# A change to a kernel

A Trainium2 kernel in Tile. Each change is traced through the code before it is run; then its result is given, and at the end why.

## The inputs

From the reference program:

~~~python
D_MODEL = 1024
BATCH = 1
SEQ = 256
DEPTH = 2
GRID_W = 64
CTX_LEN = 256
HEAD_DIM = 64
A_HEADS = 4
A_KV_HEADS = 2
A_BLOCK = 128
A_WINDOW = 128
ROPE_BASE = 10000.0
SSD_HEADS = 8
SSD_HEAD_DIM = 64
SSD_INNER = SSD_HEADS * SSD_HEAD_DIM
SSD_GROUPS = 2
SSD_STATE = 64
SSD_CONV = 5
SSD_CHUNK = 128
SSD_CONV_DIM = SSD_INNER + 2 * SSD_GROUPS * SSD_STATE
NA_HEADS = 4
NA_WIN_ROWS = 8
NA_WIN_COLS = 16
A_WIDTH = A_HEADS * HEAD_DIM
NA_WIDTH = NA_HEADS * HEAD_DIM
D_MIX = A_WIDTH + SSD_INNER + NA_WIDTH
A_IN = (A_HEADS + 2 * A_KV_HEADS) * HEAD_DIM
SSD_IN = SSD_INNER + SSD_CONV_DIM + 2 * SSD_HEADS
NA_IN = 3 * NA_WIDTH
N_IN = A_IN + SSD_IN + NA_IN
MOE_GROUPS = 4
MOE_EXPERTS = 8
MOE_TOPK = 2
D_EXPERT = 256
N_MOD = 6
RMS_EPS = 1e-6
NEG_INF = -1e30
kernel_name = 'hybrid_parallel_heads_diffusion_trunk'
F32 = jnp.float32
~~~

The reference program's inputs, by name, type and shape:

~~~text
x: float32 [1, 256, 1024]
c: float32 [1, 1024]
ctx: float32 [1, 256, 1024]
c_ctx: float32 [1024]
w_mod: float32 [2, 1024, 6144]
b_mod: float32 [2, 6144]
g_mix: float32 [2, 1024]
w_in: float32 [2, 1024, 2576]
attn_sink: float32 [2, 4]
ssd_conv_w: float32 [2, 5, 768]
ssd_conv_b: float32 [2, 768]
ssd_dt_bias: float32 [2, 2, 8]
ssd_a_log: float32 [2, 2, 8]
ssd_d: float32 [2, 8]
ssd_norm_g: float32 [2, 512]
na_rpb: float32 [2, 4, 15, 31]
w_out: float32 [2, 1024, 1024]
g_ffn: float32 [2, 1024]
w_router_group: float32 [2, 1024, 4]
b_router_group: float32 [2, 4]
w_router_expert: float32 [2, 1024, 32]
b_router_expert: float32 [2, 32]
w_exp_gate: float32 [2, 4, 8, 1024, 256]
w_exp_up: float32 [2, 4, 8, 1024, 256]
w_exp_down: float32 [2, 4, 8, 256, 1024]
g_final: float32 [1024]
~~~

## The kernel

This version passes the check below. Parts that the changes do not touch are left out, as marked.

~~~python
from contextlib import ExitStack
import concourse.bass as bass
import concourse.tile as tile
from concourse import mybir
from concourse._compat import with_exitstack
F32 = mybir.dt.float32
FR = mybir.dt.float32r
BF = mybir.dt.bfloat16
I32 = mybir.dt.int32
AF = mybir.ActivationFunctionType
ALU = mybir.AluOpType
AX = mybir.AxisListType
PSUM = bass.MemoryType.PSUM
DRAM = bass.MemoryType.DRAM
P = 128
D = 1024
KD = 8
EPS = 1e-6
BIGIDX = float(1 << 20)
SLOTS = 64
NEXP = 32
def _columns(*widths):
    out, n = {}, 0
    for name, w in widths:
        out[name] = (n, w)
        n += w
    return out, n
_CCOLS, NCC = _columns(("ident", 128), ("iota", 128), ("iota16", 16), ("w4", 4), ("w8", 8), ("hlc", 12))
_MCOLS, NMC = _columns(("triLE", 128), ("triGE", 128), ("sf", 128), ("sb", 128), ("ones", 128), ("cos", 256),
                       ("sin", 256))
@with_exitstack
def backbone(ctx: ExitStack, tc, I, out, dbg=None):
    nc = tc.nc
    V, S, G, T = nc.vector, nc.scalar, nc.gpsimd, nc.tensor
    def dump(name, ap):
        if dbg is not None and name in dbg:
            nc.scalar.dma_start(dbg[name], ap)
    per = ctx.enter_context(tc.tile_pool(name="per", bufs=1))
    ring = ctx.enter_context(tc.tile_pool(name="ring", bufs=1))
    o1 = ctx.enter_context(tc.tile_pool(name="o1", bufs=1))
    psum = ctx.enter_context(tc.tile_pool(name="psum", bufs=1, space=PSUM))
    dram = ctx.enter_context(tc.tile_pool(name="dram", bufs=1, space=DRAM))
    BANKS = {"mm": 2, "sp": 2, "tp": 1, "ys": 1, "sd": 1, "mod": 1}
    def ps(tag, shape=(P, 512)):
        return psum.tile(list(shape), F32, tag=tag, name=tag, bufs=BANKS[tag])
    NRING = 3
    NRING2 = (11, 12)
    def unit(src):
        n = src.shape[-1]
        t = ring.tile([P, 2048], F32, tag="w", name="w", bufs=NRING)
        nc.sync.dma_start(t[:, :n], src)
        return t
    def bcast_row(tile_, src, eng=nc.scalar):
        eng.dma_start(tile_, bass.AP(tensor=src.tensor, offset=src.offset, ap=[[0, P]] + list(src.ap)[-1:]))
    X = per.tile([P, 4, D], F32, name="X")
    cst = per.tile([P, NCC], F32, name="cst")
    onesb = per.tile([P, P], BF, name="onesb")
    sbb = per.tile([P, P], BF, name="sbb")
    gmx = per.tile([P, 2, 2, KD], F32, name="gmx")
    ssx = per.tile([P, 4, 2], F32, name="ssx")
    nhalf = per.tile([P, 4], F32, name="nhalf")
    V.memset(nhalf, -0.5)
    V.memset(onesb, 1.0)
    def C(name):
        o, n = _CCOLS[name]
        return cst[:, o:o + n]
    ident = C("ident")
    modrow = dram.tile([2, 2, 4, D], F32, name="modrow")
    h2d = dram.tile([512, D], F32, name="h2d")
    MD = {}
    def mod_setup(pool):
        cc = pool.tile([P, KD, 32], F32, name="cc")
        bm = pool.tile([24, 512], F32, name="bm")
        cin = pool.tile([P, 3, KD, 2], F32, name="cin")
# ... lines 75 to 79 left out
        nc.scalar.dma_start(gmx, I["gmix"])
        V.memset(cc, 0.0)
        V.tensor_scalar_mul(cin[:, 1], cin[:, 0], 0.5)
        S.activation(cin[:, 2], cin[:, 1], AF.Tanh)
        V.scalar_tensor_tensor(cc[:, :, 0:2], cin[:, 2], 1.0, cin[:, 1], op0=ALU.add, op1=ALU.mult)
        MD.update(cc=cc, bm=bm, pool=pool)
    mcols = {}
    def mod_gen(l, q, load):
        p = ps("mod")
        for k in range(KD):
            for h in range(2):
                w = load(I["wmod"][l, q, k, h], k % 2)
                for g in range(4):
                    T.matmul(p[32 * g:32 * g + 32, h * 256:(h + 1) * 256], MD["cc"][:, k, :], w[:, g * 256:(g + 1) * 256],
                             start=(k == 0 and h == 0), stop=False)
                if (k, h) != (KD - 1, 1):
                    yield
        for g in range(4):
            r = l * 12 + q * 4 + g
            T.matmul(p[32 * g:32 * g + 32, :], ident[0:24, r:r + 1].to_broadcast([24, 32]), MD["bm"],
                     start=False, stop=True)
        msb = MD["pool"].tile([P, 512], F32, tag="msb", name="msb", bufs=1)
        V.tensor_copy(msb, p)
        mc = per.tile([P, 2, KD, 2], F32, name=f"mc{l}{q}")
        p = ps("mod", (P, 4, 4, 32))
        for c in range(4):
            T.transpose(p[:, c].rearrange("p g r -> p (g r)"), msb[:, c * P:(c + 1) * P], ident)
        for g in range(4):
            V.tensor_copy(mc[:, g // 2, (g % 2) * 4:(g % 2) * 4 + 4, :], p[:, :, g, 0:2])
        if q != 1:
            ac = per.tile([P, KD, 2], F32, name=f"ac{l}{q}")
            V.scalar_tensor_tensor(ac, mc[:, 1 if q == 0 else 0], 1.0,
                                   gmx[:, q // 2, l, :, None].to_broadcast([P, KD, 2]), op0=ALU.add, op1=ALU.mult)
            mcols[l, q // 2, "a"] = ac
        if q != 2:
            mcols[l, q, "b"] = mc[:, q]
        if q > 0:
            for g in range(4):
                dst = modrow[l, :, 2 * q + g // 2 - 2, (g % 2) * 512:(g % 2) * 512 + 512]
                nc.scalar.dma_start(dst, msb[32 * g:32 * g + 2])
        yield
    def chain(*gens):
        for g in gens:
            yield from g
    def row(l, j, m, tile_):
        bcast_row(tile_, modrow[l, j, m - 2], nc.sync)
    def rstd_of(pool, ss, n, cnt):
        ms = pool.tile([P, cnt], F32, tag="ms", name="ms")
        rs = pool.tile([P, cnt], F32, tag="rs", name="rs")
        V.tensor_scalar(ms, ss, 1.0 / n, EPS, op0=ALU.mult, op1=ALU.add)
        G.tensor_tensor(rs, ms, nhalf[:, 0:cnt], op=ALU.pow)
        return rs
    ncopy = [0]
    def pcopy(dst, src):
        ncopy[0] += 1
        if ncopy[0] % 2:
            S.copy(dst, src)
        else:
            V.tensor_copy(dst, src)
    def squares(t, hv):
        S.activation(ps("sp"), X[:, t, hv * 512:(hv + 1) * 512], AF.Square, accum_out=ssx[:, t, hv:hv + 1])
    def wunit(l, u):
        if (l, u) in pre:
            return pre.pop((l, u))
        return unit(I["win"][l, u])
    pre = {}
    def mixers(l, mods, first_mods):
        need_ctx = l == 0
        NTK = 512
        nq = NTK if need_ctx else 256
        with ExitStack() as es:
            big = es.enter_context(tc.tile_pool(name=f"abig{l}", bufs=1))
            tp = es.enter_context(tc.tile_pool(name=f"atmp{l}", bufs=1))
            sm = es.enter_context(tc.tile_pool(name=f"asm{l}", bufs=6))
            if l == 0:
                mod_setup(tp)
            cstm = big.tile([P, NMC], F32, name="cstm")
            identb = big.tile([P, P], BF, name="identb")
            mb = big.tile([P, 2, P], BF, name="mb")
# ... lines 159 to 161 left out
            def M_(name):
                o, n = _MCOLS[name]
                return cstm[:, o:o + n]
# ... lines 165 to 167 left out
            def s2(shape, name):
                return tp.tile([P] + shape, F32, tag="s2", name=name, bufs=6)
            def t4(shape, name):
                return tp.tile([P] + shape, F32, tag="t4", name=name, bufs=4)
            def t2(shape, name):
                return tp.tile([P] + shape, F32, tag="t2", name=name, bufs=5)
            xh = big.tile([P, KD, NTK], FR, name="xh")
            xl = big.tile([P, KD, NTK], FR, name="xl")
            late = l == 0
            def modulate(ks, s, x_, eng=V):
                seg = slice(s * 256, (s + 1) * 256)
                V.tensor_copy(xh[:, ks, seg], x_)
                eng.tensor_tensor(xl[:, ks, seg], x_, xh[:, ks, seg].bitcast(F32), op=ALU.subtract)
            def normalised(ts, xn):
                s1 = sm.tile([P, 4], F32, tag="ss", name="s1")
                n = len(ts)
                V.tensor_tensor(s1[:, 0:n], ssx[:, ts[0]:ts[0] + n, 0], ssx[:, ts[0]:ts[0] + n, 1], op=ALU.add)
                rs = rstd_of(sm, s1[:, 0:n], D, n)
                for i, t in enumerate(ts):
                    if n == 4 and t == 2:
                        S.activation(xn[i], X[:, t, :], AF.Copy, scale=rs[:, i:i + 1])
                    else:
                        V.tensor_scalar_mul(xn[i], X[:, t, :], rs[:, i:i + 1])
            def transposed(k2, s, xn):
                p = ps(("sp", ("ys", "sd")[s])[k2 % 2], (P, 2, 256))
                for kk in range(2):
                    for i in range(2):
                        k = k2 * 2 + kk
                        T.transpose(p[:, kk, i * P:(i + 1) * P], xn[i][:, k * P:(k + 1) * P], ident)
                return p
            def split(w, n, eng=V):
                wh = tp.tile([P, 1024], FR, tag="wh", name="wh", bufs=2)[:, :n]
                wl = tp.tile([P, 1024], FR, tag="wl", name="wl", bufs=2)[:, :n]
                S.copy(wh, w)
                eng.tensor_tensor(wl, w, wh.bitcast(F32), op=ALU.subtract)
                return wh, wl
            class Tiles:
                def __init__(self, order):
                    self.order, self.w, self.ahead = list(order), {}, None
                    self.fetch()
                def fetch(self):
                    if not self.order:
                        self.ahead = None
                        return
                    u, ti = self.order.pop(0)
                    if u not in self.w:
                        self.w = {u: wunit(l, u)}
                    self.ahead = split(self.w[u][:, ti * 1024:(ti + 1) * 1024], 1024,
                                       G if l == 1 and (u, ti) == (0, 0) else V)
                def next(self):
                    wh, wl = (a.rearrange("p (k m) -> p k m", k=KD) for a in self.ahead)
                    self.fetch()
                    p = ps("mm")
                    for k in range(KD):
                        T.matmul(p, wh[:, k], xh[:, k], start=(k == 0), stop=False)
                        T.matmul(p, wh[:, k], xl[:, k], start=False, stop=False)
                        T.matmul(p, wl[:, k], xh[:, k], start=False, stop=(k == KD - 1))
                    return p
            def first_tiles():
                return Tiles((u, i) for u in range(3) for i in range(2))
            if late:
                xf = o1.tile([P, KD, NTK], F32, tag="oT", name="xf")
# ... lines 230 to 239 left out
                for k in range(KD):
                    for s in range(2):
                        seg = slice(s * 256, (s + 1) * 256)
                        if s:
                            S.activation(xf[:, k, seg], xf[:, k, seg], AF.Identity, bias=bc[:, k, s:s + 1],
                                         scale=ac[:, k, s:s + 1])
                        else:
                            V.tensor_scalar(xf[:, k, seg], xf[:, k, seg], ac[:, k, s:s + 1], bc[:, k, s:s + 1],
                                            op0=ALU.mult, op1=ALU.add)
                        modulate(slice(k, k + 1), s, xf[:, k:k + 1, seg])
                tl = first_tiles()
            else:
                tl = first_tiles()
                xn = o1.tile([P, 4, D], F32, tag="oT", name="xn")
                normalised(range(4), [xn[:, t] for t in range(4)])
                ac, bc = mcols[l, 0, "a"], mcols[l, 0, "b"]
                for k2 in range(4):
                    for s in range(2):
                        p = transposed(k2, s, [xn[:, 2 * s], xn[:, 2 * s + 1]])
                        x_ = s2([2, 256], "xf")
                        for kk in range(2):
                            k = 2 * k2 + kk
                            if s and kk:
                                V.tensor_scalar(x_[:, kk], p[:, kk], ac[:, k, s:s + 1], bc[:, k, s:s + 1],
                                                op0=ALU.mult, op1=ALU.add)
                            else:
                                S.activation(x_[:, kk], p[:, kk], AF.Identity, bias=bc[:, k, s:s + 1],
                                             scale=ac[:, k, s:s + 1])
                        modulate(slice(2 * k2, 2 * k2 + 2), s, x_, V if s else G)
            cw = big.tile([P, 6, 5], F32, name="cw")
            cb = big.tile([P, 6], F32, name="cb")
            dcol = big.tile([P, 4], F32, name="dcol")
            gcol = big.tile([P, 4], F32, name="gcol")
            dtb = big.tile([P, 16], F32, name="dtb")
            alg = big.tile([P, 16], F32, name="alg")
            snk = big.tile([P, 4], F32, name="snk")
# ... lines 276 to 286 left out
            def wN(ws, n, outs):
                def part(i):
                    w = ws[i // 2][:, (i % 2) * 2 * n:(i % 2 + 1) * 2 * n]
                    return [a.rearrange("p (k m) -> p k m", k=2) for a in split(w, 2 * n)]
                ahead = part(0)
                for i in range(4):
                    wh, wl = ahead
                    if i < 3:
                        ahead = part(i + 1)
                    for t, p in enumerate(outs):
                        tok = slice(t * P, (t + 1) * P)
                        for k2 in range(2):
                            k = 2 * i + k2
                            T.matmul(p[:, :n], xh[:, k, tok], wh[:, k2], start=(k == 0), stop=False)
                            T.matmul(p[:, :n], xh[:, k, tok], wl[:, k2], start=False, stop=False)
                            T.matmul(p[:, :n], xl[:, k, tok], wh[:, k2], start=False, stop=(k == KD - 1))
            xc = big.tile([P, 6, NTK], F32, name="xc")
            for ct in range(6):
                ns = 1 if (ct == 5 and not need_ctx) else 2
                n = 256 * ns
                p = tl.next()
# ... lines 308 to 322 left out
            vt = big.tile([P, 4, 384], F32, name="vt")
            dt = big.tile([P, 4, 16], F32, name="dt")
            wn = [wunit(l, 3), wunit(l, 4)]
            u0 = big.tile([P, 4, 16], F32, name="u0")
            outs = [ps("mm"), ps("mm"), ps("sp"), ps("sp")]
# ... lines 328 to 332 left out
            ab = sm.tile([P, 4, 16], F32, tag="sp0", name="ab", bufs=1)
            ee = sm.tile([P, 4, 16], F32, tag="sp1", name="ee", bufs=1)
            e2 = sm.tile([P, 4, 16], F32, tag="sp2", name="e2", bufs=1)
            q = sm.tile([P, 4, 16], F32, tag="sp3", name="q", bufs=1)
# ... lines 337 to 348 left out
            av = big.tile([P, 4, 16], F32, name="av")
            V.tensor_tensor(av, dt, alg[:, None, :].to_broadcast([P, 4, 16]), op=ALU.mult)
            dump(f"dt{l}", dt)
            p = ps("sd")
# ... lines 353 to 355 left out
            wd = big.tile([P, 2, 4, 8], F32, name="wd")
            tot = big.tile([P, 4, 2, 4], F32, name="tot")
            S.activation(wd, p[:, 0:64].rearrange("p (d t h) -> p d t h", d=2, t=4), AF.Exp)
            V.tensor_tensor(wd, wd, dt.rearrange("p t (d h) -> p d t h", d=2), op=ALU.mult)
            pt = p[:, 64:128].rearrange("p (t d g h) -> p t d g h", t=4, d=2, g=2)
            for g in range(2):
                S.activation(tot[64 * g:64 * g + 64], pt[64 * g:64 * g + 64, :, :, g, :], AF.Exp)
            xnat = big.tile([P, 4, 512], F32, name="xnat")
            Bn = big.tile([P, 4, P], F32, name="Bn")
            for t in range(4):
                p = ps("sd", (P, 4, P))
                for ct in range(4):
                    T.transpose(p[:, ct, :], xc[:, ct, t * P:(t + 1) * P], ident)
                pcopy(xnat[:, t, :], p.rearrange("p c n -> p (c n)"))
            pB = ps("sd", (P, 4, P))
# ... lines 371 to 374 left out
            def state(t, d):
                xd = s2([8, 64], "xd")
                for g in range(2):
                    V.tensor_tensor(xd[:, 4 * g:4 * g + 4], xnat[:, t].rearrange("p (c g n) -> p g c n", c=4, g=2)[:, g],
                                    wd[:, d, t, 4 * g:4 * g + 4, None].to_broadcast([P, 4, 64]), op=ALU.mult)
                p = ps("sd")
                for g in range(2):
                    T.matmul(p[64 * g:64 * g + 64, 0:256], Bn[:, t, 64 * g:64 * g + 64],
                             xd[:, 4 * g:4 * g + 4, :].rearrange("p h n -> p (h n)"), start=True, stop=True)
                return p[:, 0:256].rearrange("p (h n) -> p h n", h=4)
            prev = {}
            def advance(st0, t, d, st, name):
                o = big.tile([P, 4, 64], F32, name=name)
                V.tensor_tensor(o, st0, tot[:, t, d, :, None].to_broadcast([P, 4, 64]), op=ALU.mult)
                V.tensor_tensor(o, o, st, op=ALU.add)
                return o
            cf = big.tile([P, 4, 64], F32, name="cf")
            V.tensor_copy(cf, state(2, 0))
            cbk = big.tile([P, 4, 64], F32, name="cbk")
# ... lines 394 to 400 left out
            oT = o1.tile([P, 8, 512], F32, tag="oT", name="oT")
            def ssd_chunk(t):
                tok = slice(t * P, (t + 1) * P)
                M = {}
# ... lines 405 to 414 left out
                    p = ps("sd", (P, 4, P))
# ... lines 416 to 422 left out
                for g in range(2):
                    rows = slice(64 * g, 64 * g + 64)
                    p = ps("sd", (P, 4, P))
                    T.matmul(p, sf, M[g][:, 0], start=True, stop=False)
                    T.matmul(p, sb, M[g][:, 1], start=False, stop=True)
                    E = s2([4, P], "E")
# ... lines 429 to 435 left out
                    pc = ps("sd")
# ... lines 437 to 440 left out
                psY = ps("ys", (P, 4, P))
# ... lines 442 to 454 left out
            def silu_half(dst, p, n):
                zh = s2([512], "zh")
                S.activation(zh[:, :n], p[:, :n], AF.Copy, scale=0.5)
                th = s2([512], "zt")
                S.activation(th[:, :n], p[:, :n], AF.Tanh, scale=0.5)
                V.scalar_tensor_tensor(dst, th[:, :n], 1.0, zh[:, :n], op0=ALU.add, op1=ALU.mult)
            def z_tile(i, p):
                silu_half(oT[:, 2 + i, :], p, NTK)
            def natural(u, post):
                ws = [wunit(l, u), wunit(l, u + 1)]
                outs = [ps("mm"), ps("mm")]
# ... lines 466 to 469 left out
                    tr = ps("tp", (P, 4, P))
# ... lines 471 to 475 left out
            def z_post(y, p):
                silu_half(y, p, 512)
                return [oT[:, 2:6, :]]
            def q_post(y, p):
                S.activation(y, p, AF.Copy, scale=0.125)
                return [oT[:, 0:2, :], oT[:, 6:8, :]]
            def ssd_gate(s):
                seg = slice(s * 256, (s + 1) * 256)
                pn = ps("sd")
# ... lines 485 to 496 left out
                pb = ps("sd")
# ... lines 498 to 500 left out
                for ct in range(4):
                    V.scalar_tensor_tensor(oT[:, 2 + ct, seg], oT[:, 2 + ct, seg], gcol[:, ct:ct + 1], pb[:, 0:256],
                                           op0=ALU.mult, op1=ALU.mult)
            def rope(x_):
                sh = s2([256], "sh")
                V.stream_shuffle(sh, x_, [i ^ 16 for i in range(32)])
                V.tensor_tensor(sh, sh, M_("sin"), op=ALU.mult)
                V.tensor_tensor(x_, x_, M_("cos"), op=ALU.mult)
                V.tensor_tensor(x_, x_, sh, op=ALU.add)
            def attn_pair(kT, seg, voff, oidx, sinks=None, wmask=False, bias=None):
# ... lines 511 to 513 left out
                PT = [t4([4, 256], "PT") for _ in range(2)]
                for qb in range(2):
# ... lines 516 to 519 left out
                        sp = ps("sp")
# ... lines 521 to 523 left out
                    for hf in range(2):
# ... lines 525 to 530 left out
                        mx = sm.tile([P, 1], F32, tag="mx", name="mx")
# ... lines 532 to 537 left out
                        l_ = sm.tile([P, 1], F32, tag="l", name="l_")
                        S.activation(pr[:, :n], sp[:, :n], AF.Exp, bias=mx, accum_out=l_)
                        if sinks is not None:
                            es_ = sm.tile([P, 1], F32, tag="es", name="es_")
# ... lines 542 to 545 left out
                        tr = ps("tp", (P, 4, P))
# ... lines 547 to 549 left out
                po = ps("tp")
# ... lines 551 to 555 left out
            kA = big.tile([P, NTK], F32, name="kA")
            kN = big.tile([P, 2, NTK], F32, name="kN")
# ... lines 558 to 560 left out
            def attn_A(i):
                attn_pair(kA, 0, (0, 64), i, sinks=(i, 2 + i), wmask=True)
                if need_ctx:
                    attn_pair(kA, 1, (0, 64), i, sinks=(i, 2 + i))
            def attn_N(i):
                nb = []
                for hf in range(2):
                    b_ = t2([2, 256], "nb")
                    nc.scalar.dma_start(b_, I["nab"][l, 2 * i + hf])
                    nb.append(b_)
                vo = (128 + 128 * i, 128 + 128 * i + 64)
                attn_pair(kN[:, i], 0, vo, 6 + i, bias=nb)
                if need_ctx:
                    attn_pair(kN[:, i], 1, vo, 6 + i)
            def q_tile(i, p):
                S.activation(oT[:, i, :], p, AF.Copy, scale=0.125)
            if need_ctx:
                tl = Tiles([(5, 0), (5, 1), (6, 0), (6, 1), (7, 0), (7, 1), (8, 0), (8, 1), (9, 0), (9, 1), (10, 0)])
                def tile_():
                    p = tl.next()
                    mods(3)
                    return p
# ... lines 583 to 618 left out
    def projection_and_experts(l, oT):
        nt = 4 if l == 0 else 2
        nj = 2 if l == 0 else 1
        with ExitStack() as es:
            big = es.enter_context(tc.tile_pool(name=f"bbig{l}", bufs=1))
            tmp = es.enter_context(tc.tile_pool(name=f"btmp{l}", bufs=1))
            sm = es.enter_context(tc.tile_pool(name=f"bsm{l}", bufs=2))
            rt = es.enter_context(tc.tile_pool(name=f"brt{l}", bufs=1))
            ring2 = es.enter_context(tc.tile_pool(name=f"ring2{l}", bufs=1))
            def t4(shape, name, dtype=F32):
                return tmp.tile([P] + shape, dtype, tag="t4", name=name, bufs=4)
            def ab(name):
                return tmp.tile([P, D], F32, tag="ab", name=name, bufs=4)
            cnt = [0]
            def eunit(src, rest=False):
                c = cnt[0]
                cnt[0] += 1
                if not rest and (c < NRING or 4 <= c < 90 and (89 - c) % (NRING + NRING2[l]) < NRING):
                    return unit(src)
                t = ring2.tile([P, 2048], F32, tag="w2", name="w2", bufs=NRING2[l])
                nc.sync.dma_start(t, src)
                return t
            wo = [eunit(I["wout"][l, i]).rearrange("p (k n) -> p k n", k=4) for i in range(4)]
            gr = []
            for j in range(nj):
                g_ = big.tile([P, D], F32, tag="gr", name="gr", bufs=nj)
                row(l, j, 2, g_)
                gr.append(g_)
            wr = big.tile([P, KD, 36], F32, name="wr")
            nc.sync.dma_start(wr, I["wr"][l])
            br = big.tile([P, 36], F32, name="br")
            bcast_row(br, I["br"][l], nc.sync)
            iotk = big.tile([P, nt * P], F32, name="iotk")
# ... lines 652 to 657 left out
            for j in range(0 if on_pe else nj):
                a_, b_ = ab("a2"), ab("b2")
                row(l, j, 4, a_)
                row(l, j, 3, b_)
                V.scalar_tensor_tensor(a_, a_, 1.0, gf, op0=ALU.add, op1=ALU.mult)
                a2.append(a_)
                b2.append(b_)
            wra, lb = [], []
            for j in range(nj):
                w_ = big.tile([P, KD, 36], F32, name=f"wra{j}")
                V.tensor_tensor(w_, wr, mcols[l, 1, "a"][:, :, j:j + 1].to_broadcast([P, KD, 36]), op=ALU.mult)
                p = ps("tp")
                for k in range(KD):
                    T.matmul(p[:, 0:36], mcols[l, 1, "b"][:, k, j:j + 1].to_broadcast([P, P]), wr[:, k, :],
                             start=(k == 0), stop=(k == KD - 1))
                l_ = big.tile([P, 36], F32, name=f"lb{j}")
# ... lines 674 to 676 left out
            def rtile(shape, name, dtype=F32):
                return rt.tile([P] + shape, dtype, name=name)
            hlc = C("hlc").rearrange("p (t c) -> p t c", t=4)
            L = rtile([nt, 36], "L")
# ... lines 681 to 688 left out
            if on_pe:
                SV = rtile([nt, 16], "SV")
                h2h = big.tile([P, nt, D], FR, name="h2h")
                h2l = big.tile([P, nt, D], FR, tag="h2l", name="h2l")
# ... lines 693 to 697 left out
            G.memset(base[32:33, :, 16:32], 512.0)
            def over(x_, *shape):
                return x_.to_broadcast([P] + list(shape))
            def small(shape, name):
                return sm.tile([P] + shape, F32, tag=name, name=name, bufs=1)
            def first_max(src, w, shape, m_, o_):
                c_ = small(shape[:2], "fc")
                wb = over(C(w)[:, None, None, :], *shape)
                V.tensor_reduce(m_, src, axis=AX.X, op=ALU.max)
                V.tensor_tensor(o_, src, over(m_[:, :, :, None], *shape), op=ALU.is_equal)
                V.tensor_tensor(o_, o_, wb, op=ALU.mult)
                V.tensor_reduce(c_, o_, axis=AX.X, op=ALU.max)
                V.tensor_tensor(o_, wb, over(c_[:, :, :, None], *shape), op=ALU.is_equal)
# ... lines 711 to 713 left out
                pp = ps("ys")[:, 0:32 * n].rearrange("p (t e) -> p t e", t=n)
# ... lines 715 to 735 left out
            def table(A_, t0, t1):
                n = t1 - t0
                ts = slice(t0, t1)
                for k in range(2):
                    V.tensor_tensor(A_[:, k, ts], over(C("iota")[:, None, :], n, P), over(pos[:, ts, k:k + 1], n, P),
                                    op=ALU.is_equal)
                if on_pe:
                    sv = small([n, 16], "sv")
                    V.tensor_tensor(SV[:, ts], O16[:, ts, 0], over(pos[:, ts, 0:1], n, 16), op=ALU.mult)
                    V.tensor_tensor(sv, O16[:, ts, 1], over(pos[:, ts, 1:2], n, 16), op=ALU.mult)
                    V.tensor_tensor(SV[:, ts], SV[:, ts], sv, op=ALU.add)
            def slots(A_, src, dst, bank):
                p = ps(bank)
                for t in range(nt):
                    for k in range(2):
                        T.matmul(p[:, 0:48], A_[:, k, t], src[:, k, t].rearrange("p c n -> p (c n)"),
                                 start=(k == 0 and t == 0), stop=(k == 1 and t == nt - 1))
                V.tensor_reduce(dst, p[:, 0:48].rearrange("p (c n) -> p n c", c=3), axis=AX.X, op=ALU.add)
            def weights():
# ... lines 755 to 768 left out
                V.tensor_copy(wp[:, :, 1], wr_)
                V.tensor_tensor(wr_, wr_, wp[:, :, 1], op=ALU.subtract)
                V.tensor_copy(wp[:, :, 2], wr_)
                for k in range(2):
                    V.tensor_tensor(Bw[:, k], over(O16[:, :, k, None, :], nt, 3, 16),
                                    over(wp[:, :, :, k:k + 1], nt, 3, 16), op=ALU.mult)
            def project(t, hv):
                cs = slice(hv * 512, (hv + 1) * 512)
                p = ps("mm")
                for k in range(KD):
                    T.matmul(p, oT[:, k, t * P:(t + 1) * P], wo[2 * hv + k // 4][:, k % 4, :],
                             start=(k == 0), stop=(k == KD - 1))
                V.tensor_tensor(p, p, gr[t // 2][:, cs], op=ALU.mult)
                V.tensor_tensor(X[:, t, cs], X[:, t, cs], p, op=ALU.add)
                squares(t, hv)
            for t in range(nt):
                project(t, 0)
            for t in range(nt):
                project(t, 1)
                j = t // 2
                xT = t4([KD, P], "xT")
                for k4 in range(2):
                    p = ps("sp", (P, 4, P))
                    for k in range(4):
                        T.transpose(p[:, k, :], X[:, t, (k4 * 4 + k) * P:(k4 * 4 + k + 1) * P], ident)
                    pcopy(xT[:, k4 * 4:k4 * 4 + 4, :], p)
                p = ps("tp")
                for k in range(KD):
                    T.matmul(p[:, 0:36], xT[:, k, :], wra[j][:, k, :], start=(k == 0), stop=(k == KD - 1))
                s1 = sm.tile([P, 1], F32, tag="s1", name="s1")
# ... lines 799 to 815 left out
            A1 = sm.tile([P, 2, nt, P], BF, tag="st", name="A1")
# ... lines 817 to 819 left out
            pp = ps("tp")
# ... lines 821 to 825 left out
            for j in range(nj):
                g_ = big.tile([P, D], F32, tag="gr", name="g2", bufs=nj)
                row(l, j, 5, g_)
                g2.append(g_)
            xg_ = o1.tile([P, 4, D], F32, tag="oT", name="xg_", bufs=1)
            if not on_pe:
                for i in range(4):
                    G.memset(xg_[:, i, :], 0.0)
            def fetch_tokens(itok, p_):
                if p_ < 16:
                    G.indirect_dma_start(xg_[:, p_ % 4, :], None, h2d[0:nt * P, :],
                                         bass.IndirectOffsetOnAxis(ap=itok[:, p_:p_ + 1], axis=0),
                                         bounds_check=nt * P - 1, oob_is_err=False)
            def moe_round(first):
                A_ = A1
                if not first:
                    A_ = sm.tile([P, 2, nt, P], BF, tag="st", name="A_")
                    table(A_, 0, nt)
                tokv = sm.tile([P, 16], F32, tag="tokv", name="tokv")
                slots(A_, Bc, tokv, "ys")
                if not on_pe:
                    itok = sm.tile([P, 16], I32, tag="itok", name="itok")
# ... lines 848 to 852 left out
                wsl = sm.tile([P, 16], F32, tag="wsl", name="wsl")
                slots(A_, Bw, wsl, "sd")
                if nj == 2:
                    isx = sm.tile([P, 16], F32, tag="isx", name="isx")
                    isc = sm.tile([P, 16], F32, tag="isc", name="isc")
# ... lines 858 to 864 left out
                def gather_pe(q):
                    a_, b_ = mcols[l, 1, "a"], mcols[l, 1, "b"]
                    sel = sm.tile([P, nt, 2, P], FR, tag="selg", name="sel_", bufs=1)
# ... lines 868 to 873 left out
                        pq = ps("sp", (P, 2, 2 * P))
# ... lines 875 to 884 left out
                    return [xT[:, :, 0:P], xT[:, :, P:2 * P]]
                def gather_dma(p_):
                    xT = ab("xT").rearrange("p (k n) -> p k n", k=KD)
                    for k4 in range(2):
                        pq = ps("sp", (P, 4, P))
                        for k in range(4):
                            kk = k4 * 4 + k
                            T.transpose(pq[:, k, :], xg_[:, p_ % 4, kk * P:(kk + 1) * P], ident)
                        pcopy(xT[:, k4 * 4:k4 * 4 + 4, :], pq)
                    fetch_tokens(itok, p_ + 4)
                    return xT
                last = [None]
                def behind(i_):
                    if last[0] is not None:
                        tc.add_manual_dep(i_.ins, last[0].ins.name,
                                          mybir.DependencyInfo(mybir.DependencyClass.NoSync, mybir.DependencyReason.DATA),
                                          reason="order on the tensor engine")
                    last[0] = i_
                def gate_up(ph, xT, ws, ks):
                    for k in ks:
                        for e in range(2):
                            behind(T.matmul(ph[64 * e:64 * e + 64, :], xT[:, k, 64 * e:64 * e + 64],
                                            ws[e][k // 4][:, (k % 4) * 512:(k % 4 + 1) * 512],
                                            start=(k == 0), stop=(k == KD - 1)))
                def silu_up(ph):
                    th = sm.tile([P, 256], F32, tag="hth", name="hth", bufs=1)
                    S.activation(th, ph[:, 0:256], AF.Tanh, scale=0.5)
                    hg = sm.tile([P, 256], F32, tag="hg", name="hg", bufs=1)
                    V.scalar_tensor_tensor(hg, th, 1.0, ph[:, 0:256], op0=ALU.add, op1=ALU.mult)
                    V.scalar_tensor_tensor(hg, hg, 0.5, ph[:, 256:512], op0=ALU.mult, op1=ALU.mult)
                    return hg
                def gate_rows(p_):
                    if nj == 1:
                        return g2[0]
                    gs_ = ab("gs_")
                    S.activation(gs_, g2[1], AF.Copy, scale=isc[:, p_:p_ + 1])
                    V.scalar_tensor_tensor(gs_, g2[0], isx[:, p_:p_ + 1], gs_, op0=ALU.mult, op1=ALU.add)
                    return gs_
                def hidden(hg):
                    pq = ps("mm", (P, 2, P))
                    for f in range(2):
                        behind(T.transpose(pq[:, f, :], hg[:, f * P:(f + 1) * P], ident))
                    hT_ = sm.tile([P, 2, P], F32, tag="hT", name="hT_")
                    pcopy(hT_, pq)
                    return hT_
                def down(p_, hT_, ws, gs_):
# ... lines 931 to 933 left out
                        py = ps(("ys", "sd")[hv])
# ... lines 935 to 943 left out
                    st_ = sm.tile([P, nt * P], FR, tag="st", name="st_")
                    V.tensor_scalar(st_, iotk, tokv[:, p_:p_ + 1], None, op0=ALU.is_equal)
                    return yh, yl, st_
                def combine(ys, ts, last=False):
                    for t0 in range(ts[0], ts[-1] + 1, 2):
                        part = [(t, hv, ps((("mod", "tp"), ("ys", "sd"))[t % 2][hv]))
# ... lines 950 to 962 left out
                xTs, y, now = {}, None, None
                def gather(p_):
                    if p_ in xTs or p_ > 15:
                        return
                    if on_pe:
                        xTs[p_], xTs[p_ + 1] = gather_pe(p_ // 2)
                    else:
                        xTs[p_] = gather_dma(p_)
                gather(0)
                for p_ in range(16):
                    ws = [[], []]
                    for i in range(3):
                        for e in range(2):
                            ws[e].append(eunit(I["wexp"][l, p_ + 16 * e, i], not first))
                    gs_ = gate_rows(p_)
                    ph = ps("mm")
                    gate_up(ph, xTs[p_], ws, range(KD // 2))
                    if y:
                        combine([y], range(nt // 2, nt))
# ... lines 982 to 993 left out
            if l == 1:
                gl = big.tile([P, nt, D], F32, tag="h2l", name="gl")[:, 0]
                bcast_row(gl, I["gfin"], nc.sync)
            if l == 0:
                pre.update({(1, u): wunit(1, u) for u in range(NRING)})
# ... lines 999 to 1004 left out
            if l == 1:
                for t in range(2):
                    s1 = sm.tile([P, 1], F32, tag="s1", name="s1")
# ... lines 1008 to 1010 left out
                    for hv in range(2):
                        cs = slice(hv * 512, (hv + 1) * 512)
                        V.scalar_tensor_tensor(o[:, cs], X[:, t, cs], rs, gl[:, cs], op0=ALU.mult, op1=ALU.mult)
                        nc.sync.dma_start(out[0, t * P:(t + 1) * P, cs], o[:, cs])
    def mload(src, alt):
        t = MD["pool"].tile([P, 1024], F32, tag="m", name="m", bufs=2)
        nc.sync.dma_start(t, src)
        return t
    def mload0(src, alt):
        return unit(src) if alt else mload(src, alt)
    def first_mods(pool):
        for _ in mod_gen(0, 0, mload0):
            pass
    rest = chain(*(mod_gen(l, q, mload) for l, q in ((0, 1), (0, 2), (1, 0), (1, 1), (1, 2))))
    def mods(n):
        for _ in range(n):
            next(rest, None)
    for l in range(2):
        oT = mixers(l, mods, first_mods)
# ... lines 1030 to 1033 left out
    def put(name, a):
        t, (o, n) = (c, _CCOLS[name]) if name in _CCOLS else (m, _MCOLS[name])
        t[:, o:o + n] = a
# ... lines 1037 to 1062 left out
        tok = tt * P + np.arange(P)
# ... lines 1064 to 1068 left out
def _pack(inputs):
# ... lines 1070 to 1073 left out
    L = 2
# ... lines 1075 to 1085 left out
    def hcols(base, h):
        return np.arange(base + 64 * h, base + 64 * h + 64)
    def pair(base, a, b):
        return np.concatenate([hcols(base, a), hcols(base, b)])
    perm = np.concatenate([pair(0, i, 4 + i) for i in range(4)])
    xs = [X0 + perm[128 * i:128 * (i + 1)] for i in range(4)]
    BC = [np.arange(X0 + 512, X0 + 640), np.arange(X0 + 640, X0 + 768)]
# ... lines 1093 to 1100 left out
    def put_tiles(l, u, tiles):
        for i, cols in enumerate(tiles):
            wi[l, u, :, i * 1024:(i + 1) * 1024] = w[l][:, cols].reshape(KD, P, P).transpose(1, 0, 2).reshape(P, 1024)
    def put_natural(l, u, cols):
        n = len(cols)
        for h in range(2):
            wi[l, u + h, :, :4 * n] = w[l][h * 512:(h + 1) * 512, cols].reshape(4, P, n).transpose(1, 0, 2).reshape(P, 4 * n)
# ... lines 1108 to 1151 left out
def kernel(**inputs):
# ... lines 1153 to 1158 left out
    arrays, I = {}, {}
    for name, a in _pack(inputs).items():
        arrays[f"in_{name}_dram"] = a
        I[name] = nc.dram_tensor(f"in_{name}_dram", a.shape, _mybir.dt.from_np(a.dtype), kind="ExternalInput").ap()
    out = nc.dram_tensor("out_0_dram", (1, 256, D), _mybir.dt.from_np(_np.dtype("float32")), kind="ExternalOutput").ap()
# ... lines 1164 to 1168 left out
~~~

## The check

Each version is built for the chip and then run in the instruction-level simulator with its race detector on. The run must end, and the outputs must be finite and agree with the reference within bounds. A version can fail by a data race, a semaphore race, a deadlock, NaN or inf, wrong values, a read of memory that it has not written, or a refusal by the build. The simulator fills memory that was never written with NaN and refuses most reads of bytes that still belong to an earlier tile. Tile gives a tile its slot at its first write; tiles of one tag take their slots in the order in which the code first writes them, while other ready work may be reordered; a deadlock over slots is found when the kernel is built.

## Change 1, to the kernel above

~~~diff
--- before.py
+++ after.py
@@ -43,11 +43,13 @@
     BANKS = {"mm": 2, "sp": 2, "tp": 1, "ys": 1, "sd": 1, "mod": 1}
     def ps(tag, shape=(P, 512)):
         return psum.tile(list(shape), F32, tag=tag, name=tag, bufs=BANKS[tag])
-    NRING = 3
-    NRING2 = (11, 12)
-    def unit(src):
+    RING = {"w": 3, "x4": 4, "sp": 2, "xn": 1, "m": 1}
+    NRING2 = (3, 4)
+    def slot(tag, dtype=F32):
+        return ring.tile([P, 2048], dtype, tag=tag, name=tag, bufs=RING[tag])
+    def unit(src, tag="w"):
         n = src.shape[-1]
-        t = ring.tile([P, 2048], F32, tag="w", name="w", bufs=NRING)
+        t = slot(tag)
         nc.sync.dma_start(t[:, :n], src)
         return t
     def bcast_row(tile_, src, eng=nc.scalar):
@@ -82,7 +84,7 @@
         V.tensor_scalar_mul(cin[:, 1], cin[:, 0], 0.5)
         S.activation(cin[:, 2], cin[:, 1], AF.Tanh)
         V.scalar_tensor_tensor(cc[:, :, 0:2], cin[:, 2], 1.0, cin[:, 1], op0=ALU.add, op1=ALU.mult)
-        MD.update(cc=cc, bm=bm, pool=pool)
+        MD.update(cc=cc, bm=bm, pool=pool, m=slot("m"), n=0)
     mcols = {}
     def mod_gen(l, q, load):
         p = ps("mod")
@@ -137,7 +139,7 @@
         else:
             V.tensor_copy(dst, src)
     def squares(t, hv):
-        S.activation(ps("sp"), X[:, t, hv * 512:(hv + 1) * 512], AF.Square, accum_out=ssx[:, t, hv:hv + 1])
+        S.activation(ps("mod"), X[:, t, hv * 512:(hv + 1) * 512], AF.Square, accum_out=ssx[:, t, hv:hv + 1])
     def wunit(l, u):
         if (l, u) in pre:
             return pre.pop((l, u))
@@ -171,13 +173,16 @@
                 return tp.tile([P] + shape, F32, tag="t4", name=name, bufs=4)
             def t2(shape, name):
                 return tp.tile([P] + shape, F32, tag="t2", name=name, bufs=5)
-            xh = big.tile([P, KD, NTK], FR, name="xh")
-            xl = big.tile([P, KD, NTK], FR, name="xl")
+            xh_, xl_ = ([slot("x4", FR).rearrange("p (k n) -> p k n", k=4) for _ in range(2)] for _ in range(2))
+            def xh(k, ts=slice(0, NTK), n=1):
+                return xh_[k // 4][:, k % 4:k % 4 + n, ts]
+            def xl(k, ts=slice(0, NTK), n=1):
+                return xl_[k // 4][:, k % 4:k % 4 + n, ts]
             late = l == 0
-            def modulate(ks, s, x_, eng=V):
+            def modulate(k, n, s, x_, eng=V):
                 seg = slice(s * 256, (s + 1) * 256)
-                V.tensor_copy(xh[:, ks, seg], x_)
-                eng.tensor_tensor(xl[:, ks, seg], x_, xh[:, ks, seg].bitcast(F32), op=ALU.subtract)
+                V.tensor_copy(xh(k, seg, n), x_)
+                eng.tensor_tensor(xl(k, seg, n), x_, xh(k, seg, n).bitcast(F32), op=ALU.subtract)
             def normalised(ts, xn):
                 s1 = sm.tile([P, 4], F32, tag="ss", name="s1")
                 n = len(ts)
@@ -196,8 +201,7 @@
                         T.transpose(p[:, kk, i * P:(i + 1) * P], xn[i][:, k * P:(k + 1) * P], ident)
                 return p
             def split(w, n, eng=V):
-                wh = tp.tile([P, 1024], FR, tag="wh", name="wh", bufs=2)[:, :n]
-                wl = tp.tile([P, 1024], FR, tag="wl", name="wl", bufs=2)[:, :n]
+                wh, wl = (a[:, :n] for a in slot("sp", FR).rearrange("p (a n) -> a p n", a=2))
                 S.copy(wh, w)
                 eng.tensor_tensor(wl, w, wh.bitcast(F32), op=ALU.subtract)
                 return wh, wl
@@ -219,9 +223,9 @@
                     self.fetch()
                     p = ps("mm")
                     for k in range(KD):
-                        T.matmul(p, wh[:, k], xh[:, k], start=(k == 0), stop=False)
-                        T.matmul(p, wh[:, k], xl[:, k], start=False, stop=False)
-                        T.matmul(p, wl[:, k], xh[:, k], start=False, stop=(k == KD - 1))
+                        T.matmul(p, wh[:, k], xh(k)[:, 0], start=(k == 0), stop=False)
+                        T.matmul(p, wh[:, k], xl(k)[:, 0], start=False, stop=False)
+                        T.matmul(p, wl[:, k], xh(k)[:, 0], start=False, stop=(k == KD - 1))
                     return p
             def first_tiles():
                 return Tiles((u, i) for u in range(3) for i in range(2))
@@ -246,7 +250,7 @@
                         else:
                             V.tensor_scalar(xf[:, k, seg], xf[:, k, seg], ac[:, k, s:s + 1], bc[:, k, s:s + 1],
                                             op0=ALU.mult, op1=ALU.add)
-                        modulate(slice(k, k + 1), s, xf[:, k:k + 1, seg])
+                        modulate(k, 1, s, xf[:, k:k + 1, seg])
                 tl = first_tiles()
             else:
                 tl = first_tiles()
@@ -265,7 +269,7 @@
                             else:
                                 S.activation(x_[:, kk], p[:, kk], AF.Identity, bias=bc[:, k, s:s + 1],
                                              scale=ac[:, k, s:s + 1])
-                        modulate(slice(2 * k2, 2 * k2 + 2), s, x_, V if s else G)
+                        modulate(2 * k2, 2, s, x_, V if s else G)
             cw = big.tile([P, 6, 5], F32, name="cw")
             cb = big.tile([P, 6], F32, name="cb")
             dcol = big.tile([P, 4], F32, name="dcol")
@@ -297,9 +301,9 @@
                         tok = slice(t * P, (t + 1) * P)
                         for k2 in range(2):
                             k = 2 * i + k2
-                            T.matmul(p[:, :n], xh[:, k, tok], wh[:, k2], start=(k == 0), stop=False)
-                            T.matmul(p[:, :n], xh[:, k, tok], wl[:, k2], start=False, stop=False)
-                            T.matmul(p[:, :n], xl[:, k, tok], wh[:, k2], start=False, stop=(k == KD - 1))
+                            T.matmul(p[:, :n], xh(k, tok)[:, 0], wh[:, k2], start=(k == 0), stop=False)
+                            T.matmul(p[:, :n], xh(k, tok)[:, 0], wl[:, k2], start=False, stop=False)
+                            T.matmul(p[:, :n], xl(k, tok)[:, 0], wh[:, k2], start=False, stop=(k == KD - 1))
             xc = big.tile([P, 6, NTK], F32, name="xc")
             for ct in range(6):
                 ns = 1 if (ct == 5 and not need_ctx) else 2
@@ -360,7 +364,7 @@
             pt = p[:, 64:128].rearrange("p (t d g h) -> p t d g h", t=4, d=2, g=2)
             for g in range(2):
                 S.activation(tot[64 * g:64 * g + 64], pt[64 * g:64 * g + 64, :, :, g, :], AF.Exp)
-            xnat = big.tile([P, 4, 512], F32, name="xnat")
+            xnat = slot("xn").rearrange("p (t n) -> p t n", t=4)
             Bn = big.tile([P, 4, P], F32, name="Bn")
             for t in range(4):
                 p = ps("sd", (P, 4, P))
@@ -629,16 +633,41 @@
                 return tmp.tile([P] + shape, dtype, tag="t4", name=name, bufs=4)
             def ab(name):
                 return tmp.tile([P, D], F32, tag="ab", name=name, bufs=4)
-            cnt = [0]
-            def eunit(src, rest=False):
+            R2 = NRING2[l]
+            ahead = (R2 - 1) * ["w2"] + (2 - nt // 2) * 2 * ["w"]
+            first_turn = ahead + ["sp", "sp", "x4", "x4"] + ["x4", "x4", "w", "w2", "xn", "m"] + (nt // 2 - 1) * 2 * ["w"]
+            last_turn = 3 * ["w"] + 2 * ["sp"] + 4 * ["x4"] + ["xn", "m"] + R2 * ["w2"]
+            turn = len(last_turn)
+            fetched, cnt = {}, [0]
+            def w2(dtype=F32):
+                return ring2.tile([P, 2048], dtype, tag="w2", name="w2", bufs=R2)
+            def eunit(p_, i, e, rest=False):
+                if (p_, i, e) in fetched:
+                    return fetched.pop((p_, i, e))
+                src = I["wexp"][l, p_ + 16 * e, i]
                 c = cnt[0]
                 cnt[0] += 1
-                if not rest and (c < NRING or 4 <= c < 90 and (89 - c) % (NRING + NRING2[l]) < NRING):
-                    return unit(src)
-                t = ring2.tile([P, 2048], F32, tag="w2", name="w2", bufs=NRING2[l])
+                if rest:
+                    tag = last_turn[3 + c % (turn - 3)]
+                elif l == 0 and c >= 96 - turn:
+                    tag = last_turn[c - 96]
+                else:
+                    tag = first_turn[c % turn]
+                if tag != "w2":
+                    return unit(src, tag)
+                t = w2()
                 nc.sync.dma_start(t, src)
                 return t
-            wo = [eunit(I["wout"][l, i]).rearrange("p (k n) -> p k n", k=4) for i in range(4)]
+            def prefetch(n):
+                for c in range(cnt[0], cnt[0] + n):
+                    key = (c // 6, c % 6 // 2, c % 2)
+                    fetched[key] = eunit(*key)
+            wo = [unit(I["wout"][l, i], ("xn", "m", "w", "w")[i]) for i in range(4)]
+            wh, wl = [], []
+            for i, tags in enumerate((("sp", "sp"), ("x4", "x4"), ("x4", "x4"), ("w", "w2"))):
+                for x_, tag in zip((wh, wl), tags):
+                    x_.append(w2(FR) if tag == "w2" else slot(tag, FR))
+            wo, wh, wl = ([w.rearrange("p (k n) -> p k n", k=4) for w in x_] for x_ in (wo, wh, wl))
             gr = []
             for j in range(nj):
                 g_ = big.tile([P, D], F32, tag="gr", name="gr", bufs=nj)
@@ -662,6 +691,7 @@
                 V.scalar_tensor_tensor(a_, a_, 1.0, gf, op0=ALU.add, op1=ALU.mult)
                 a2.append(a_)
                 b2.append(b_)
+            prefetch(len(ahead))
             wra, lb = [], []
             for j in range(nj):
                 w_ = big.tile([P, KD, 36], F32, name=f"wra{j}")
@@ -772,19 +802,50 @@
                 for k in range(2):
                     V.tensor_tensor(Bw[:, k], over(O16[:, :, k, None, :], nt, 3, 16),
                                     over(wp[:, :, :, k:k + 1], nt, 3, 16), op=ALU.mult)
-            def project(t, hv):
+            ow = nt * P
+            nk = 2048 // ow
+            def split_w(i):
+                for k in range(4):
+                    S.copy(wh[i][:, k], wo[i][:, k])
+                    (V, G)[i % 2].tensor_tensor(wl[i][:, k], wo[i][:, k], wh[i][:, k].bitcast(F32), op=ALU.subtract)
+            def split_o(k0, tags):
+                h_, l_ = (slot(t_, FR).rearrange("p (k n) -> p k n", k=nk) for t_ in tags)
+                for k in range(k0, k0 + nk):
+                    o_ = oT[:, k, 0:ow]
+                    S.copy(h_[:, k - k0], o_)
+                    V.tensor_tensor(l_[:, k - k0], o_, h_[:, k - k0].bitcast(F32), op=ALU.subtract)
+                    op[k] = h_[:, k - k0], l_[:, k - k0]
+            def product(p, t, hv, k):
+                a_, b_ = (x_[:, t * P:(t + 1) * P] for x_ in op[k])
+                h_, w_ = (x_[2 * hv + k // 4][:, k % 4, :] for x_ in (wh, wl))
+                T.matmul(p, a_, h_, start=(k == 0), stop=False)
+                T.matmul(p, a_, w_, start=False, stop=False)
+                T.matmul(p, b_, h_, start=False, stop=(k == KD - 1))
+            def residual(p, t, hv):
                 cs = slice(hv * 512, (hv + 1) * 512)
-                p = ps("mm")
-                for k in range(KD):
-                    T.matmul(p, oT[:, k, t * P:(t + 1) * P], wo[2 * hv + k // 4][:, k % 4, :],
-                             start=(k == 0), stop=(k == KD - 1))
                 V.tensor_tensor(p, p, gr[t // 2][:, cs], op=ALU.mult)
                 V.tensor_tensor(X[:, t, cs], X[:, t, cs], p, op=ALU.add)
                 squares(t, hv)
+            op = {}
+            split_w(0)
+            split_w(1)
+            split_o(0, ("xn", "m"))
+            split_w(2)
+            split_w(3)
+            if nk < KD:
+                split_o(nk, ("w", "w"))
+            pt = [ps(("mm", "mm", "ys", "sd")[t]) for t in range(nt)]
+            for k in range(KD):
+                for t in range(nt):
+                    product(pt[t], t, 0, k)
             for t in range(nt):
-                project(t, 0)
+                residual(pt[t], t, 0)
+            prefetch(4)
             for t in range(nt):
-                project(t, 1)
+                p = ps("mm")
+                for k in range(KD):
+                    product(p, t, 1, k)
+                residual(p, t, 1)
                 j = t // 2
                 xT = t4([KD, P], "xT")
                 for k4 in range(2):
@@ -973,7 +1034,7 @@
                     ws = [[], []]
                     for i in range(3):
                         for e in range(2):
-                            ws[e].append(eunit(I["wexp"][l, p_ + 16 * e, i], not first))
+                            ws[e].append(eunit(p_, i, e, not first))
                     gs_ = gate_rows(p_)
                     ph = ps("mm")
                     gate_up(ph, xTs[p_], ws, range(KD // 2))
@@ -995,7 +1056,7 @@
                 gl = big.tile([P, nt, D], F32, tag="h2l", name="gl")[:, 0]
                 bcast_row(gl, I["gfin"], nc.sync)
             if l == 0:
-                pre.update({(1, u): wunit(1, u) for u in range(NRING)})
+                pre.update({(1, u): wunit(1, u) for u in range(RING["w"])})
             nr = nc.values_load(nri[0:1, 0:1], min_val=0, max_val=7)
             with tc.If(nr > 0):
                 with tc.For_i(0, nr):
@@ -1013,7 +1074,8 @@
                         V.scalar_tensor_tensor(o[:, cs], X[:, t, cs], rs, gl[:, cs], op0=ALU.mult, op1=ALU.mult)
                         nc.sync.dma_start(out[0, t * P:(t + 1) * P, cs], o[:, cs])
     def mload(src, alt):
-        t = MD["pool"].tile([P, 1024], F32, tag="m", name="m", bufs=2)
+        MD["n"] += 1024
+        t = MD["m"][:, MD["n"] % 2048:MD["n"] % 2048 + 1024]
         nc.sync.dma_start(t, src)
         return t
     def mload0(src, alt):
~~~

### Trace

1. The diff in order.
 - `RING`, `NRING2`, `slot`, `unit`: ring tags w (3), x4 (4), sp (2), xn (1), m (1), each [P, 2048]; ring2 shrinks from 11/12 to 3/4.
 - `mod_setup`, `mload`: one "m" tile, used as two halves.
 - `squares`: PSUM scratch moves from tag sp to tag mod.
 - `xh`, `xl`, `modulate`, `split`, the matmuls in `Tiles` and `wN`, `xnat`: the same data, now in ring tags x4, sp, xn.
 - `eunit`, `prefetch`, `wo`, `wh`, `wl`: a tag schedule per expert unit, and early fetches.
 - `split_w`, `split_o`, `product`, `residual`: a three-product output projection.
 - `pre.update` and the caller of `eunit`: new names.

2. Space. The ring is 11 slots of 8 KiB = 88 KiB. In mixers 0 the old sum was w 24 + xh/xl 32 + wh/wl 16 + xnat 8 + m 8 = 88 KiB. In the experts the old sums were 24 + 88 = 112 and 24 + 96 = 120; the new ones are 88 + 24 = 112 and 88 + 32 = 120. Mixers 1 gains the 8 KiB of m, but lacks what `mod_setup` and `mod_gen` put into layer 0's pool (cc 1 KiB, bm 2 KiB, cin 192 bytes, msb 2 KiB) beside the old m. No growth beyond layer 0's own peak appears.

3. The "m" tile. n = 1024 selects [1024:2048], n = 2048 selects [0:1024], and so on alternately. The third load overwrites the first half after its matmuls; Tile tracks the write-after-read through tile accesses. In bounds, ordered.

4. `squares` on `ps("mod")`. ScalarE writes 512 fp32, one bank, 4-byte dtype, which the Trainium skill's PSUM page permits. The tag has one slot, shared with `mod_gen` and `combine`; each squares tile is released after its one write. Does it sit inside an open mod accumulation? In the printed lines `squares` runs in the projection, while the mod generator uses layer 0's mixer pool. Nothing is held across it in the printed lines.

5. x4 in the mixers. First writes: xh_[0], xl_[0], then xh_[1], xl_[1]: four tiles, four slots. `xh(k, seg, n)` with k = 6, n = 2 gives rows 2:4 of the second tile; k = 7 gives 3:4. `xh(k)[:, 0]` is [P, 512], as before. The layout holds.

6. `split`: `slot("sp", FR).rearrange("p (a n) -> a p n", a=2)` is unpacked by iteration. Each a is the [P, 1024] half, with the partition dim first again after indexing. Whether an access pattern iterates is builder behaviour that the Trainium skill does not say; it is not used in the verdict.

7. Turn lists. Layer 0 (nt = 4, R2 = 3): `ahead` = w2, w2; `first_turn` = 2 + 4 + 6 + 2 = 14; `last_turn` = 3 + 2 + 4 + 2 + 3 = 14. Layer 1 (nt = 2, R2 = 4): `ahead` = w2, w2, w2, w, w; `first_turn` = 5 + 4 + 6 + 0 = 15, `last_turn` = 15. Each tag's count equals its slots in both layers.

8. Layer 0's steady state. The w units of the first round near the end are c = 64, 68, 69, 78, then 82, 83, 84 by `last_turn`. Unit 84 (p_ = 14) takes the slot of 78 (p_ = 13): used in an earlier turn. xn at c = 91 replaces 80, m at 92 replaces 81, both p_ = 13 against p_ = 15. Then three `wunit(1, u)` take over 82, 83, 84. The rest loop uses the other 11 slots: c = 96 gives index 3 + 8 = 11, a w2, and unit c replaces c - 11, always an earlier p_. No cycle among experts.

9. Layer 0's projection. Tag w, by first write: wo[2], wo[3] (DMA), wh[3] (`split_w(3)`), then two tiles of `split_o(4, ("w", "w"))`. Three slots serve the first three; the last two wait for wo[2] and wo[3], whose readers, `split_w(2)` and `split_w(3)`, precede. Tag w2: two prefetched units, then wl[3]: three slots. Tags xn and m: wo[0] and wo[1] are read by `split_w(0)` and `split_w(1)` before `split_o(0, ("xn", "m"))`. `prefetch(4)` takes sp, sp, x4, x4, the slots of wh/wl[0] and [1], which only hv = 0 reads (`2 * hv + k // 4`). Layer 0 proceeds.

10. Layer 1's projection, the same walk. `wo = [unit(I["wout"][l, i], ("xn", "m", "w", "w")[i]) ...]` writes wo[2] and wo[3]: w slots 0 and 1. `x_.append(... else slot(tag, FR))` calls for wh[3] with tag w, but writes nothing, so no slot is assigned there. Next comes `prefetch(len(ahead))`, five units: c = 0, 1, 2 to w2 and c = 3, 4 to w. Unit c = 3 is written by its `dma_start`: w slot 2. Unit c = 4 is the fourth w tile by first write and needs a released slot.

11. Is wh[3] perhaps first written before the prefetch? Its only first write is in `split_w(3)`: `S.copy(wh[i][:, k], wo[i][:, k])`. That call stands after `prefetch(len(ahead))` in the code, and tiles of one tag get first writes in code order. The w order in layer 1 is therefore wo[2], wo[3], c3, c4, wh[3]; wh[3] is fifth.

12. Releases. wo[2] is read by `split_w(2)`, which writes x4 tiles and can run; its slot 0 goes to c4. wh[3] needs another slot among {wo[3], c3, c4}. wo[3] is read by `split_w(3)`, whose first instruction is the copy that writes wh[3] itself: it cannot be released before wh[3] has a slot. c3 is key (0, 1, 1) and c4 is key (0, 2, 0); they go through `fetched.pop` to expert turn p_ = 0 and are read only there.

13. Can turn 0 run first? Its tokens are gathered from the layer's normalised state, which needs `residual(p, t, 1)`, hence `product` with hv = 1 and k = 4..7, which reads wh[2 * 1 + 1] = wh[3]. So c3 and c4 wait on wh[3], wh[3] waits on c3, c4 or wo[3], and wo[3] waits on wh[3]. Closed cycle. If c4 instead took wo[3]'s slot, it would only wait longer; no assignment frees a slot.

14. w2 in layer 1: three prefetched units plus wl[3] fill R2 = 4, no conflict. `split_o(0, ("xn", "m"))` with nk = 8 covers all of k, and the w branch is skipped, so layer 1 has no other user of w there.

15. Operands of the remaining parts: `split_w` on G reads and writes SBUF only; `residual` has one PSUM tensor input per instruction; the op tiles are FR against FR weights, shaped [P, 128] by [P, 512]. pt takes banks mm, mm, ys, sd in layer 0: four separate banks, each with its own accumulation group. Nothing there fails earlier.

16. Weighing. The slot cycle on tag w in layer 1 holds on every schedule, because the order of first writes is fixed, and it is met while the kernel is built, before any simulation. The iteration in step 6 remains an unknown of the builder. The forecast is a deadlock over the w slots: wh[3] was requested before the prefetch but is first written after it.

Verdict before the run: it deadlocks (chance of passing: 6 in 100).

### Result

The version deadlocked.

~~~text
DeadlockException: Deadlock detected!
Tile xn_9061 (needed by I-9062, InstDMACopy from kernel.py::53) is waiting for a slot of tag 'xn' (without tag= or offset=, a tile's tag is its name) of pool 'ring' (bufs=1); all of that tag's slots are held by xn_8539.
Tile m_9063 (needed by I-9064, InstDMACopy from kernel.py::53) is waiting for a slot of tag 'm' (without tag= or offset=, a tile's tag is its name) of pool 'ring' (bufs=1); all of that tag's slots are held by m_8540.
Tile w_8470 (needed by I-8565, InstTensorCopy from kernel.py::809) is waiting for a slot of tag 'w' (without tag= or offset=, a tile's tag is its name) of pool 'ring' (bufs=3); all of that tag's slots are held by w_8462, w_8486, w_8488.
Tile ys_8790 (needed by I-8791, InstMatmult from kernel.py::745) is waiting for a slot of tag 'ys' (without tag= or offset=, a tile's tag is its name) of pool 'psum' (bufs=1); all of that tag's slots are held by ys_8699.
Tile g2_8834 (needed by I-8835, InstDMACopy from kernel.py::56) is waiting for a slot of tag 'gr' of pool 'bbig1' (bufs=1); all of that tag's slots are held by gr_8472.
Tile sp_9139 (needed by I-9140, InstDMACopy from kernel.py::53) is waiting for a slot of tag 'sp' (without tag= or offset=, a tile's tag is its name) of pool 'ring' (bufs=2); all of that tag's slots are held by sp_8631, sp_8633.
Tile x4_9143 (needed by I-9144, InstDMACopy from kernel.py::53) is waiting for a slot of tag 'x4' (without tag= or offset=, a tile's tag is its name) of pool 'ring' (bufs=4); all of that tag's slots are held by x4_8635, x4_8637, x4_8950, x4_8952.
If the tiles on a line above must be live at the same time, raise bufs= for their tag or give some of them another tag.
  line 1226, in kernel: with _tile.TileContext(nc) as tc:
~~~

## Trying a fix

Steps 10 to 13 found this: w_8470 is wh[3], waiting at its copy in split_w(3), I-8565; w_8462 is wo[3], and w_8486 and w_8488 are the prefetched units 3 and 4. Those two must be fetched after split_w(3); the other lines wait downstream.

~~~diff
--- before.py
+++ after.py
@@ -692,5 +692,5 @@
                 a2.append(a_)
                 b2.append(b_)
-            prefetch(len(ahead))
+            prefetch(R2 - 1)
             wra, lb = [], []
             for j in range(nj):
@@ -833,4 +833,5 @@
             split_w(2)
             split_w(3)
+            prefetch(len(ahead) - (R2 - 1))
             if nk < KD:
                 split_o(nk, ("w", "w"))
~~~

In layer 1 the w order becomes wo[2], wo[3], wh[3], unit 3, unit 4: the first three fill the slots, and the units inherit those of wo[2] and wo[3] once split. Layer 0 fetches 2 and then 0 units, so it is unchanged, and no space is added. The tag schedule keeps its order. What remains is a race or wrong values that the deadlock hid, in the three-product projection or the shared m tile. Chance of passing: 85 in 100.

The patched version passed the check.

The build and simulation pass, so the patch cures the fault; on a chip the patched version was not run. "Those two must be fetched after split_w(3)" is too strong: unit 3 could stay early, with `wh[3]` taking the slot of `wo[2]` and only unit 4 moved. The patch thus gives up the early fetch of unit 3. The run shows neither the race nor the wrong values that the forecast feared.

## Why change 1 failed

The deciding rule is in the statement of the check: a slot is given at the first write, and one tag's first writes follow code order. So the `slot(tag, FR)` call for `wh[3]` holds nothing against a fetch that is written before `split_w(3)`.

Before the change, the projection multiplied `wo` directly. No split tile shared a tag with the fetched units, and in the code no fetch of an expert unit stood ahead of the projection.

On a chip. The build stops while the instructions are being ordered, so no program exists and nothing reaches a chip.

The trace in hindsight. The forecast was right, and steps 10 to 13 decided it. Step 8 is false where it says "unit c replaces c - 11": at c = 96 the tag is w2, and the oldest w2 is 93 (85 is an sp unit); c = 99 takes sp from 85, 14 back. The relation holds from c = 107 on, and its conclusion, an earlier turn, stands. Step 6 left the iteration over the rearranged slot open; the patched version passed with it, so it was accepted. The trace named no second fault, and the run of the patched version showed none. Step 4 leaned on the partly unprinted `combine`, without effect on the verdict.

To carry over. When fetches into a shared slot tag are issued ahead, list that tag's first writes in code order for every layer or branch, counting a reserved tile where it is first written, and check that each tile that needs a slot finds one whose holder can be released without that tile. An earlier holder may wait on a later tile as long as another slot is left for it: in the patched version `wo[3]` still waits on `wh[3]`, which has the third slot.
